# A change to a kernel

A Trainium2 kernel in raw Bass. Each change is traced through the code before it is run; then its result is given, and at the end why.

## The inputs

From the reference program:

~~~python
D_MODEL = 1024
BATCH = 1
SEQ = 256
DEPTH = 2
GRID_W = 64
CTX_LEN = 256
N_HEADS = 8
N_KV_HEADS = 2
HEAD_DIM = 64
GROUP = N_HEADS // N_KV_HEADS
WINDOW = 128
BLOCK = 128
ROPE_BASE = 10000.0
ROPE_FREQS = HEAD_DIM // 4
CONF_W = 256
CONF_K = 31
SC_W = 256
SC_K = 3
FN_W = 256
FN_GROUPS = 4
FN_GROUP_W = FN_W // FN_GROUPS
N_BRANCH = 4
Q_W = N_HEADS * HEAD_DIM
KV_W = N_KV_HEADS * HEAD_DIM
IN_SIZES = (Q_W, KV_W, KV_W, 2 * CONF_W, SC_W, SC_W, SC_W, FN_W, N_BRANCH * D_MODEL)
IN_W = Q_W + 2 * KV_W + 2 * CONF_W + 3 * SC_W + FN_W + N_BRANCH * D_MODEL
D_FF = 2816
FFN_K = 3
EPS = 1e-6
NEG_INF = -1e30
kernel_name = "hybrid_parallel_mixer_dit_block"
_drawn_inputs = setup_inputs
def setup_inputs(seed: int = 0) -> dict:
    key = jax.random.key(seed)
    ks = jax.random.split(key, 25)
    D = D_MODEL
    def nrm(k, shape, s):
        return jax.random.normal(k, shape, jnp.float32) * s
    return {
        "x": nrm(ks[0], (BATCH, SEQ, D), 1.0),
        "c": nrm(ks[1], (BATCH, D), 1.0),
        "ctx": nrm(ks[2], (BATCH, CTX_LEN, D), 1.0),
        "c_ctx": nrm(ks[3], (D,), 1.0),
        "w_ada": nrm(ks[4], (DEPTH, D, 6 * D), 0.5 * D ** -0.5),
        "b_ada": nrm(ks[5], (DEPTH, 6 * D), 0.02),
        "g_mix": 1.0 + nrm(ks[6], (DEPTH, D), 0.02),
        "w_in": nrm(ks[7], (DEPTH, D, IN_W), D ** -0.5),
        "attn_sink": nrm(ks[8], (DEPTH, N_HEADS), 1.0),
        "conf_dw_w": nrm(ks[9], (DEPTH, CONF_K, CONF_W), CONF_K ** -0.5),
        "conf_dw_b": nrm(ks[10], (DEPTH, CONF_W), 0.02),
        "conf_ln_g": 1.0 + nrm(ks[11], (DEPTH, CONF_W), 0.02),
        "conf_ln_b": nrm(ks[12], (DEPTH, CONF_W), 0.02),
        "sc_w": nrm(ks[13], (DEPTH, SC_K, SC_W), SC_K ** -0.5),
        "w_br_attn": nrm(ks[14], (DEPTH, Q_W, D), Q_W ** -0.5),
        "w_br_conf": nrm(ks[15], (DEPTH, CONF_W, D), CONF_W ** -0.5),
        "w_br_sconv": nrm(ks[16], (DEPTH, SC_W, D), SC_W ** -0.5),
        "w_br_fourier": nrm(ks[17], (DEPTH, FN_W, D), FN_W ** -0.5),
        "w_out": nrm(ks[18], (DEPTH, D, D), D ** -0.5),
        "g_ffn": 1.0 + nrm(ks[19], (DEPTH, D), 0.02),
        "w_up": nrm(ks[20], (DEPTH, D, 2 * D_FF), D ** -0.5),
        "ffn_dw_w": nrm(ks[21], (DEPTH, FFN_K, D_FF), FFN_K ** -0.5),
        "ffn_dw_b": nrm(ks[22], (DEPTH, D_FF), 0.02),
        "w_down": nrm(ks[23], (DEPTH, D_FF, D), D_FF ** -0.5),
        "g_final": 1.0 + nrm(ks[24], (D,), 0.02),
    }
def setup_inputs(seed=0):
    import zlib
    import numpy as np
    out = dict(_drawn_inputs(seed))
    spreads = {}
    factors = {'ctx': 3.307,
     'g_mix': 4.827,
     'attn_sink': 8.0,
     'conf_dw_b': 64.0,
     'conf_ln_g': 200.0,
     'conf_ln_b': 200.0,
     'g_ffn': 20.199,
     'ffn_dw_b': 29.533,
     'g_final': 23.077}
    for name, (base, spread) in spreads.items():
        noise = np.random.default_rng([zlib.crc32(name.encode()), seed]).standard_normal(out[name].shape)
        drawn = base * np.exp(spread * noise) if base else spread * noise
        out[name] = __import__('jax').numpy.asarray(drawn.astype(out[name].dtype))
    for name, factor in factors.items():
        out[name] = (out[name] * factor).astype(out[name].dtype)
    return out
~~~

## The kernel

This version passes the check below. Parts that the changes do not touch are left out, as marked.

~~~python
from contextlib import ExitStack
import concourse.bass as bass
from concourse import mybir
F32 = mybir.dt.float32
F32R = mybir.dt.float32r
BF16 = mybir.dt.bfloat16
ALU = mybir.AluOpType
ACT = mybir.ActivationFunctionType
AX = mybir.AxisListType
P = 128
D = 1024
DEPTH = 2
SEQ = 256
CTX = 256
KD = D // P
N_HEADS = 8
HEAD = 64
Q_W, KV_W = 512, 128
CONF_W, CONF_K = 256, 31
SC_W, SC_K = 256, 3
FN_W = 256
D_FF = 2816
HALF_FF = D_FF // 2 // P
EPS = 1e-6
NT = SEQ + CTX
# ... lines 26 to 31 stand in the diff
ADA_L = ADA_A + ADA_B
PHASES = [("in", 18, 8), ("fn", 8, 10), ("sc", 8, 10), ("at", 12, 8), ("cf", 8, 10), ("out", 8, 8),
          ("up0", 22, 8), ("dn0", 8, HALF_FF), ("up1", 22, 8), ("dn1", 8, HALF_FF)]
START, SIZE, LEN = {}, [], {}
for _name, _count, _tiles in PHASES:
    START[_name] = len(SIZE)
    LEN[_name] = _count
    SIZE += [_tiles] * _count
PER_LAYER = len(SIZE)
# ... lines 41 to 54 left out
FILLS = []
# ... lines 56 to 59 left out
PLACE = {_f: _p for _p, _f in enumerate(FILLS)}
# ... lines 61 to 80 left out
    _at += _n
NMAT = _at
SQUARED = {1: 0, 2: 8, 3: 16, 4: 23}
SUMMED = {1: 0, 2: 7, 3: 14, 4: 20}
MEAN_IN, SPREAD_IN = 5, 10
def normed(r, s):
    return (2 * r if r < 4 else 7) + s + 1
class Step:
    def __init__(self, n, idx, i=None):
        self.n, self.idx, self.i = n, idx, i
        self.slot = n % SLOTS
    def up(self, base, per=4):
        return base if self.i is None else base + per * self.i
    def filled(self, item, ahead=0):
        p = PLACE[(item, self.n + ahead)]
        per = 0 if self.i is None else (PLACE[(item, self.n + ahead + SLOTS)] - p) * 16 // SLOTS
        return p % SLOTS, self.up(16 * (p // SLOTS + 1), per)
def walk(eng, layer, name, step, lead=0, skip=0, keep=0):
    first, count = layer * PER_LAYER + START[name], LEN[name]
    if lead:
        skip = max(skip, -(-lead // SLOTS))
    groups = (count - keep) // SLOTS
    if groups - skip < 2:
        skip = groups = 0
    for idx in range(lead, min(skip * SLOTS, count)):
        step(Step(first + idx, idx))
    if groups:
        with eng.Fori(skip, groups) as i:
            for j in range(SLOTS):
                step(Step(first + j, j, i))
        lead = 0
    for idx in range(max(lead, groups * SLOTS), count):
        step(Step(first + idx, idx))
def program(nc, io):
    ctx = ExitStack()
    with ctx:
        base = -(-nc.sbuf_base // 32) * 32
        top = [base]
        def at(name, shape, dt, offset):
            return nc.alloc_sbuf_tensor_at(name, [P] + shape, dt, offset=offset)
        def place(name, shape, dt=F32):
            size = 4
            for s in shape:
                size *= s
            offset = top[0]
            top[0] += -(-size // 32) * 32
            return at(name, shape, dt, offset)
        SLOT = HALF_FF * P
        raw = place("raw", [SLOTS, SLOT])
        w_hi = place("w_hi", [SLOTS, SLOT], F32R)
        w_lo = place("w_lo", [SLOTS, SLOT], F32R)
        sum_off = top[0]
        ada_sum = place("ada_sum", [2, KD * P])
        X = place("X", [KD, NT])
        h_off = top[0]
        h_hi = place("h_hi", [KD, NT], F32R)
        h_lo = place("h_lo", [KD, NT], F32R)
# ... lines 138 to 143 left out
        q_off = top[0]
# ... lines 145 to 149 left out
        t_off = top[0]
        prob2 = place("prob", [2, NT])
        probT = place("probT", [2, NT])
        sqb = place("sqb", [NT])
# ... lines 154 to 158 left out
        mod = place("mod", [2, ADA_L, 2])
        gsc = place("gsc", [2, 2, KD])
        nsink = place("nsink", [DEPTH * N_HEADS])
        small = place("small", [2, 6, 2])
        band = at("band", [3, P], BF16, top[0])
# ... lines 164 to 169 stand in the diff
        mg_lo = at("mg_lo", [KD, NT], F32R, y_off + 4 * KD * NT)
        assert y_off + 4 * NT * 2 * HALF_FF <= t_off
# ... lines 172 to 177 stand in the diff
        cx = at("cx", [2, 2, SEQ + 2], F32, y_off + 4 * 18 * NT)
# ... lines 179 to 184 stand in the diff
        x_g = at("x_g", [KD, SEQ], F32, h_off)
        y_out = at("y_out", [2, D], F32, h_off + 4 * KD * NT)
        psA = [ctx.enter_context(nc.psum_tensor(f"psA{b}", [P, 512], F32)) for b in range(4)]
        psB = [ctx.enter_context(nc.psum_tensor(f"psB{b}", [P, 512], F32)) for b in range(4)]
        def reduce_bank(n):
            if n < START["fn"]:
                return psB[0]
            return psB[n % 2 + (2 if START["cf"] <= n < START["out"] else 0)]
# ... lines 193 to 198 stand in the diff
        def mix_bank(layer, n):
            return psB[1] if layer and n % 2 else psB[3]
        def turn_bank(layer, half):
            return psB[0 if layer else half]
# ... lines 203 to 206 left out
        def sem(name):
            return ctx.enter_context(nc.semaphore(name))
        raw_full = [sem(f"raw_full{s}") for s in range(SLOTS)]
        first_in = [sem(f"first_in{c}") for c in range(KD)]
        first_mm, first_row, first_turn, first_mod, wide_zero = map(sem, (
# ... lines 212 to 217 stand in the diff
        head_done, rest_done = sem("head_done"), sem("rest_done")
        chunk_done = sem("chunk_done")
        evac = sem("evac")
        ada_acc, reduced = sem("ada_acc"), sem("ada_reduced")
        folded, v_mm, v_done, spread, sq_last, half_done, x_half = map(sem, (
            "folded", "v_mm", "v_done", "spread", "sq_last", "half_done", "x_half"))
        tap_pool = sem("tap_pool")
        csil_done, nsink_done, mod_done, gsc_done = map(sem, ("csil_done", "nsink_done", "mod_done", "gsc_done"))
        sq_done, sq_sum, stat, root, inv, ht, h_head, h_rest = map(sem, (
            "sq_done", "sq_sum", "stat", "root", "inv", "ht", "h_head", "h_rest"))
        pads, rot, rope, fc_mm, fc, fn_mm, fn_head, fn_rest = map(sem, (
            "pads", "rot", "rope", "fc_mm", "fc", "fn_mm", "fn_head", "fn_rest"))
        sc_step, sc_head, sc_rest, sigd = map(sem, ("sc_step", "sc_head", "sc_rest", "sigd"))
        s_mm, negm, expd, den, pn, t_mm, pt, o_mm, o_head, o_rest = map(sem, (
            "s_mm", "negm", "expd", "den", "pn", "t_mm", "pt", "o_mm", "o_head", "o_rest"))
        tap, ln_mean, ln_xc, ln_sq, ln_var, ln_root, ln_inv, ln_n, ln_silu, ln_head, ln_rest = map(sem, (
            "tap", "ln_mean", "ln_xc", "ln_sq", "ln_var", "ln_root", "ln_inv", "ln_n", "ln_silu", "ln_head",
            "ln_rest"))
        m_sum, m_head, m_rest = map(sem, ("m_sum", "m_head", "m_rest"))
        cv, silu, hid_head, hid_rest, fin = map(sem, ("cv", "silu", "hid_head", "hid_rest", "fin"))
        fin_act, x_scaled, x_scaled_last, rows = map(sem, ("fin_act", "x_scaled", "x_scaled_last", "rows"))
# ... lines 239 to 277 left out
        block = ctx.enter_context(nc.Block())
        @block.sync
        def _(sp):
            sp.dma_start(vec[:, :], io["vec"]).then_inc(vecs_in, 16)
            def slot_free(p, shift=0):
                if p >= SLOTS:
                    item, m = FILLS[p - SLOTS]
                    if item == "w":
                        sp.wait_ge(rest_done, m + 1 + shift)
                    else:
                        sp.wait_ge(ada_acc, ADA_STEPS[m])
            def load_ada(a):
                p = PLACE[("ada", a)]
                slot_free(p)
                sp.dma_start(raw[:, p % SLOTS, 0:KD * P], io["w_ada"][a]).then_inc(raw_full[p % SLOTS], 16)
            for j in range(4):
                sp.dma_start(X[:, 2 * j:2 * j + 2, :], io["x"][:, 2 * j:2 * j + 2, :]).then_inc(x_full[j], 16)
            sp.dma_start(mat[:, 0:MAT["rot"]], io["mat"][:, 0:MAT["rot"]]).then_inc(mats_in, 16)
            for c in range(KD):
                for n in ([0, 1], [2], [3])[c] if c < 3 else []:
                    sp.dma_start(raw[:, n, 0:KD * P], io["w_in0"][n]).then_inc(raw_full[n], 16)
                if c >= FIRST_SLOTS:
                    sp.wait_ge(first_mm, c - FIRST_SLOTS + 1)
                sp.dma_start(ada_first[:, c % FIRST_SLOTS, :, :].rearrange("p k n -> p (k n)"), io["w_first"][c])\
                    .then_inc(first_in[c], 16)
            sp.dma_start(mat[:, MAT["rot"]:NMAT], io["mat"][:, MAT["rot"]:NMAT]).then_inc(mats_late, 16)
            sp.dma_start(acc[:, 0, 0:2 * P], io["band"]).then_inc(band_in, 16)
            for layer in range(DEPTH):
                for name, _, tiles in PHASES:
                    src = io[f"w_{name}{layer}"]
                    def load(st):
# ... lines 309 to 313 left out
                        if st.i is None:
                            sp.dma_start(dst, src[st.idx]).then_inc(raw_full[p % SLOTS], 16)
                            if st.n - AHEAD in ADA_AT:
                                load_ada(ADA_AT[st.n - AHEAD])
                        else:
                            sp.dma_start(dst, src[bass.ds(st.up(st.idx), 1)].rearrange("a p n -> p (a n)"))\
                                .then_inc(raw_full[p % SLOTS], 16)
                    walk(sp, layer, name, load, skip=LEN[name] if layer == 0 or name == "in" else 0)
                    if layer == 0 and name == "cf":
                        sp.wait_ge(chunk_done, START["fn"] + 1)
                        sp.wait_ge(tap, CONF_K)
                        sp.wait_ge(tap_pool, POOL_STEPS)
                        sp.wait_ge(o_mm, NB[0])
                        sp.wait_ge(evac, START["at"] + LEN["at"])
                        sp.dma_start(x_in[:, :, :], io["x"]).then_inc(x_again, 16)
            for piece in range(4):
                side, t = divmod(piece, 2)
                sp.wait_ge((fin, fin_act)[t], side + 1)
                sp.dma_start(io["out"][t, :, 512 * side:512 * side + 512], y_out[:, t, 512 * side:512 * side + 512])\
                    .then_inc(stored, 16)
            sp.wait_ge(stored, 16 * 4)
        @block.gpsimd
        def _(pool):
# ... lines 337 to 340 left out
            for layer in range(DEPTH):
                if layer:
                    pool.wait_ge(chunk_done, PER_LAYER)
# ... lines 344 to 347 left out
                n0 = layer * PER_LAYER
# ... lines 349 to 370 left out
                for j in range(CONF_K):
# ... lines 372 to 378 left out
                    pool.tensor_scalar(part, src, w, 0.0, ALU.mult, ALU.add).then_inc(tap_pool, 1)
                    pool.wait_ge(tap_pool, c0 + 2 * j + 1)
                    pool.tensor_tensor(dst, dst, part, ALU.add).then_inc(tap_pool, 1)
                def add(n, idx, o, src):
                    pool.wait_ge(evac, n + idx + 1)
                    dst = branch_sum(layer, o)
                    pool.tensor_tensor(dst, dst, src[:, 0:T], ALU.add).then_inc(m_sum, 1)
# ... lines 386 to 392 left out
                for f in range(2):
                    p0 = HALF_FF * (2 * layer + f)
                    def hidden_rest(st):
                        if st.idx % 2:
                            pair, b = st.idx // 2, (st.idx // 2) % 2
                            pool.wait_ge(hid_head, st.up(p0 + pair + 1, 2))
                            dst = hid_lo[:, bass.ds(st.up(pair, 2), 1), 0:T].rearrange("p a t -> p (a t)")
# ... lines 400 to 405 stand in the diff
                pool.tensor_scalar(x_g[:, kk, :], X[:, kk, 0:SEQ], V("g_final", kk), 0.0, ALU.mult, ALU.add)\
                    .then_inc(x_scaled, 1)
        @block.tensor
        def _(pe):
            def product(out, st, tile, hi, lo, first, last):
                w0 = w_hi[:, st.slot, tile * P:(tile + 1) * P]
                w1 = w_lo[:, st.slot, tile * P:(tile + 1) * P]
                pe.matmul(out, w0, hi, start=first, stop=False)
                pe.matmul(out, w0, lo, start=False, stop=False)
# ... lines 415 to 421 stand in the diff
                    mm = product(out, st, kk, h_hi[:, kk, 0:T], h_lo[:, kk, 0:T], kk == 0, kk == KD - 1)
                return mm
            def first_product(c):
                pe.wait_ge(first_in[c], 16)
# ... lines 426 to 449 left out
            def reduce_in_front(st):
                if st.i is None and st.n in REDUCE:
                    pe.wait_ge(evac, st.n - SLOTS + 1)
                    reduce_group(REDUCE[st.n], reduce_bank(st.n))
# ... lines 454 to 459 stand in the diff
                for st in sts:
                    begin(st)
                splits = [slice(0, T)] if r is None else [slice(SEQ * s, SEQ * (s + 1)) for s in range(T // SEQ)]
                for s, cols in enumerate(splits):
                    for kk in range(count):
                        if r is not None and s == 0 and norm_streams(r) > 1:
                            if kk == 2:
                                mean_square(r, 1)
                            if kk == 5:
                                spread_inverse(r, 1)
                        pe.wait_ge(ready[0], ready[1] + count * s + kk + 1)
                        for st in sts:
                            mm = product(psA[st.slot][:, cols], st, kk, hi[:, kk, cols], lo[:, kk, cols],
                                         kk == 0, kk == count - 1)
                            if kk == count - 1 and s == len(splits) - 1:
                                mm.then_inc(chunk_done, 1)
# ... lines 476 to 493 left out
            def mean_square(r, s):
                if s:
                    pe.wait_ge(root, normed(r, 0))
                for last, squares in enumerate((sqa, sqb)):
                    if last:
                        pe.wait_ge(sq_last, normed(r, s) - 2)
                    else:
                        pe.wait_ge(sq_sum, SUMMED[r] + 6 + s)
                    for b in range(2 * s, 2 * s + 2):
                        mm = pe.matmul(psB[0][:, b:b + 1], squares[:, b * P:(b + 1) * P], M("mean")[:, 0:1],
                                       start=(not last and b == 2 * s), stop=bool(last), skip_group_check=True)
                mm.then_inc(stat, 1)
            def spread_inverse(r, s):
                pe.wait_ge(inv, normed(r, s))
                for b in range(2 * s, 2 * s + 2):
                    mm = pe.matmul(spread_bank[s][:, b * P:(b + 1) * P], root_col[:, b:b + 1].to_broadcast([P, P]),
                                   M("ident"), start=True, stop=True)
                mm.then_inc(spread, 1)
            def norm_stat(r):
                mean_square(r, 0)
                spread_inverse(r, 0)
# ... lines 515 to 543 left out
            for layer in range(DEPTH):
                n0 = layer * PER_LAYER
# ... lines 546 to 569 left out
                for idx in range(AHEAD if layer else FIRST_LEAD, LEN["in"]):
# ... lines 571 to 576 left out
                    cols = NT if both_streams else T
# ... lines 578 to 731 left out
                def project(st):
# ... lines 733 to 738 left out
                    for kk in range(KD):
                        mm = product(psA[st.slot][:, 0:T], st, kk, mg_hi[:, kk, 0:T], mg_lo[:, kk, 0:T],
                                     kk == 0, kk == KD - 1)
                    mm.then_inc(chunk_done, 1)
# ... lines 743 to 760 stand in the diff
                    def lower(st):
                        if st.idx >= KD - 2 and T == NT and f == 1:
                            if st.idx == KD - 1:
                                last_pair(st, hid_hi, hid_lo, HALF_FF, 2)
                            return
# ... lines 766 to 770 left out
                        mm.then_inc(chunk_done, 1)
# ... lines 772 to 803 left out
        def _(act):
            def head(st, tiles):
                if st.i is None and st.n + AHEAD >= TOTAL:
                    return
                r, full = st.filled("w", AHEAD)
                act.wait_ge(raw_full[r], full)
                if st.n >= 1:
                    act.wait_ge(chunk_done, st.up(st.n))
                s = (st.n + AHEAD) % SLOTS
                act.activation(w_hi[:, s, 0:tiles * P], raw[:, r, 0:tiles * P], ACT.Copy).then_inc(head_done, 1)
            def size(st, layer, name):
                return SIZE[START[name]] if st.i is not None else SIZE[(st.n + AHEAD) % PER_LAYER]
            def early_table(func):
                act.activation(spare[:, 0:1], V("one", 0), func)
            def square(count, o, T, direct, before):
# ... lines 819 to 823 left out
                act.activation((sqa if direct else sqb)[:, 0:T], src, ACT.Square).then_inc(sq_done, 1)
            def last_squares(r, written):
# ... lines 826 to 828 left out
                act.activation(sqb[:, 0:SEQ], X[:, KD - 1, 0:SEQ], ACT.Square).then_inc(sq_last, 1)
            def stream_square(r, o, s, written):
                cols = slice(SEQ * s, SEQ * (s + 1))
# ... lines 832 to 835 left out
            def norm_root(r, s):
                act.wait_ge(stat, normed(r, s))
                act.activation(root_col[:, 2 * s:2 * s + 2], psB[0][:, 2 * s:2 * s + 2], ACT.Sqrt,
                               bias=V("eps", 0)).then_inc(root, 1)
            def last_pair(name, r, st6, st7, layer):
                head(st6, size(st6, layer, name))
                square(8 * r + 5, 5, NT, False, (evac, st6.n))
                early_table(ACT.Sqrt)
                stream_square(r, 6, 0, (x_half, 2 * r - 1))
                stream_square(r, 7, 0, (x_half, 2 * r))
# ... lines 846 to 853 stand in the diff
                    for kk in range(KD):
                        if norm_streams(r) > 1 and s == 0 and kk == 2:
                            stream_square(r, 7, 1, (evac, START["up0"] if r == 1 else PER_LAYER))
                        if norm_streams(r) > 1 and s == 0 and kk == 5:
                            norm_root(r, 1)
                        shifted_head(layer, which, s, kk)
            def shifted_head(layer, which, s, kk):
                cols = slice(s * SEQ, (s + 1) * SEQ)
                act.wait_ge(ht, 16 * (2 * layer + which) + KD * s + kk + 1)
                act.activation(h_hi[:, kk, cols], tmp[kk % 2][:, cols], ACT.Identity,
                               bias=mod[:, layer, 24 * which + kk, s:s + 1]).then_inc(h_head, 1)
# ... lines 865 to 871 left out
            for kk in range(KD):
# ... lines 873 to 877 left out
                act.activation(buf[:, 0:NT], X[:, kk, 0:NT], ACT.Square).then_inc(first_sq, 1)
# ... lines 879 to 883 left out
            for c in range(KD):
# ... lines 885 to 890 left out
                for s in range(2):
                    cols = slice(s * SEQ, (s + 1) * SEQ)
# ... lines 893 to 895 left out
            for layer in range(DEPTH):
                n0 = layer * PER_LAYER
# ... lines 898 to 942 left out
                def share(k):
                    b = b0 + k
                    for half in range(2):
                        act.wait_ge(den, 2 * b + 2)
                        act.activation(prob2[:, half, 0:wide(layer, k)], prob2[:, half, 0:wide(layer, k)], ACT.Copy,
                                       scale=small[:, b % 2, 4, half:half + 1]).then_inc(pn, 1)
# ... lines 949 to 1001 left out
                for idx in range(LEN["at"]):
# ... lines 1003 to 1010 left out
                    if idx == 7:
                        act.wait_ge(ln_var, layer + 1)
                        act.activation(sqb[:, 0:T], psB[0][:, 0:T], ACT.Sqrt, bias=V("eps", 0),
                                       scale=float(D // CONF_W)).then_inc(ln_root, 1)
                    if idx == 8:
                        for c in range(2):
                            act.wait_ge(ln_n, 2 * layer + c + 1)
                            act.activation(acc[:, c, 0:T], acc[:, c, 0:T], ACT.Silu, bias=V("ln_b", 2 * layer + c),
                                           scale=V("ln_g", 2 * layer + c)).then_inc(ln_silu, 1)
                        for c in range(2):
                            act.wait_ge(ln_silu, 2 * layer + c + 1)
                            act.activation(yc_hi[:, c, 0:T], acc[:, c, 0:T], ACT.Copy).then_inc(ln_head, 1)
                    if part < 2:
                        act.wait_ge(chunk_done, st.n + 1)
# ... lines 1025 to 1030 left out
                for idx in range(LEN["cf"]):
                    gate("cf", 3)(Step(n0 + START["cf"] + idx, idx))
                merged_head(KD - 1)
                def squares(name, r):
                    def step(st):
# ... lines 1036 to 1043 stand in the diff
                    for st in sts[:-2] if T == NT else sts:
                        squares(name, r)(st)
                    if T == NT:
                        last_pair(name, r, sts[-2], sts[-1], layer)
                all_squares("out", 2 * layer + 1)
                norm(layer, 1)
                for f in range(2):
                    p0 = HALF_FF * (2 * layer + f)
                    def hidden_head(n, pair, b):
                        act.wait_ge(evac, n)
# ... lines 1054 to 1067 stand in the diff
                            act.wait_ge(evac, st.up(st.n))
                            act.activation(tmp[b][:, 0:T], tmp[b][:, 0:T], ACT.Silu).then_inc(silu, 1)
                    walk(act, layer, f"up{f}", lift, skip=1 if layer else LEN["up0"], keep=AHEAD)
                    hidden_head(n0 + START[f"dn{f}"], HALF_FF - 1, (HALF_FF - 1) % 2)
# ... lines 1072 to 1076 left out
            act.wait_ge(inv, normed(2 * DEPTH, 0))
            for side in range(2):
                act.wait_ge(rows, 2 * side + 2)
                act.activation(y_out[:, 1, 512 * side:512 * side + 512], row_bank[2 * side + 1][:, :], ACT.Copy,
                               scale=root_col[:, 1:2]).then_inc(fin_act, 1)
        @block.vector
        def _(dve):
            def rest(st, tiles):
                if st.i is None and st.n + AHEAD >= TOTAL:
                    return
                s = (st.n + AHEAD) % SLOTS
                r, _ = st.filled("w", AHEAD)
                dve.wait_ge(head_done, st.up(st.n + AHEAD + 1))
                dve.tensor_tensor(w_lo[:, s, 0:tiles * P], raw[:, r, 0:tiles * P],
                                  w_hi[:, s, 0:tiles * P].bitcast(F32), ALU.subtract).then_inc(rest_done, 1)
            def size(st, name):
                return SIZE[START[name]] if st.i is not None else SIZE[(st.n + AHEAD) % PER_LAYER]
# ... lines 1094 to 1119 left out
            def read_mod(g, bank):
# ... lines 1121 to 1124 left out
                ps = bank[:, 0:2 * KD].rearrange("p (v c) -> p v c", v=2)
# ... lines 1126 to 1145 left out
            def add_square(count, T):
                r, o = divmod(count, 8)
                if 0 < o < 7:
# ... lines 1149 to 1151 left out
                    dve.tensor_tensor(sqa[:, 0:T], sqa[:, 0:T], sqb[:, 0:T], ALU.add).then_inc(sq_sum, 1)
            def add_stream_square(r, s):
                cols = slice(SEQ * s, SEQ * (s + 1))
                dve.wait_ge(sq_done, SQUARED[r] + 7 + s)
                dve.wait_ge(sq_sum, SUMMED[r] + 5 + s)
                dve.tensor_tensor(sqa[:, cols], sqa[:, cols], sqb[:, cols], ALU.add).then_inc(sq_sum, 1)
            def stream_residual(r, st, s):
                cols = slice(SEQ * s, SEQ * (s + 1))
                if s:
                    dve.wait_ge(chunk_done, st.n + 1)
# ... lines 1162 to 1172 left out
                add_stream_square(r, 0)
                stream_residual(r, st7, 0)
                inverse_root(r, 0)
                stream_residual(r, st6, 1)
# ... lines 1177 to 1191 stand in the diff
                                rest(st7, size(st7, name))
                            if kk == 2:
                                add_stream_square(r, 1)
                                stream_residual(r, st7, 1)
# ... lines 1196 to 1199 left out
                        if kk >= 1:
                            shifted_rest(layer, which, s, kk - 1)
            def scaled(layer, which, s, kk):
                r, cols = 2 * layer + which, slice(s * SEQ, (s + 1) * SEQ)
# ... lines 1204 to 1210 stand in the diff
                dve.scalar_tensor_tensor(h_lo[:, kk, cols], tmp[kk % 2][:, cols], mod[:, layer, 24 * which + kk, s:s + 1],
                                         h_hi[:, kk, cols].bitcast(F32), ALU.add, ALU.subtract).then_inc(h_rest, 1)
            dve.wait_ge(vecs_in, 16)
            dve.tensor_scalar(nsink[:, :], vec[:, VEC["sink"]:VEC["sink"] + DEPTH * N_HEADS], -1.0, None, ALU.mult)\
# ... lines 1215 to 1228 left out
            dve.wait_ge(spread, 2)
            for c in range(KD):
                dve.wait_ge(first_turn, c + 1)
                dve.tensor_scalar(mod[:, 0, c, :], psB[2][:, 0:2], V("b_ada", c), None, ALU.add)
                dve.tensor_scalar(gsc[:, 0, :, c], psB[2][:, 2:4], first_bias[:, c:c + 1], V("g_mix", c),
                                  ALU.add, ALU.mult).then_inc(first_mod, 1)
# ... lines 1235 to 1237 left out
                for s in range(2):
                    cols = slice(s * SEQ, (s + 1) * SEQ)
                    dve.scalar_tensor_tensor(tmp[c % 2][:, cols], X[:, c, cols], gsc[:, 0, s, c:c + 1],
                                             spread_bank[s][:, cols], ALU.mult, ALU.mult).then_inc(ht, 1)
                for s in range(2):
                    cols = slice(s * SEQ, (s + 1) * SEQ)
# ... lines 1244 to 1248 left out
            for layer in range(DEPTH):
                n0 = layer * PER_LAYER
# ... lines 1251 to 1255 left out
                for idx in range(LEN["in"]):
# ... lines 1257 to 1263 left out
                    ps = psA[st.slot]
# ... lines 1265 to 1352 left out
                def branch(name, b, place=None):
                    def step(st):
# ... lines 1355 to 1378 left out
                        ps = (psB[st.n % 2] if b == 3 else mix_bank(layer, st.n))[:, 0:T]
# ... lines 1380 to 1448 left out
                def residual(name, which, r, ada_col):
                    def step(st):
# ... lines 1451 to 1453 left out
                        dve.wait_ge(chunk_done, st.up(st.n + 1))
                        o = st.up(st.idx)
                        for s in range(S):
                            bank = psA[st.slot]
                            cols = slice(s * SEQ, (s + 1) * SEQ)
                            old = x_in if layer == 0 and name == "out" else X
                            if st.i is None:
                                dst, src = X[:, st.idx, cols], old[:, st.idx, cols]
                                g = mod[:, layer, ada_col + st.idx, s:s + 1]
                            else:
                                dst = X[:, bass.ds(o, 1), cols].rearrange("p a t -> p (a t)")
                                src = dst
# ... lines 1466 to 1471 stand in the diff
                if layer == 0:
                    dve.wait_ge(x_again, 16)
                def all_residuals(name, r, ada_col):
                    sts = [Step(n0 + START[name] + idx, idx) for idx in range(LEN[name])]
                    for st in sts[:-2] if T == NT else sts:
                        residual(name, 1, r, ada_col)(st)
                    if T == NT:
                        last_pair(name, r, sts[-2], sts[-1])
                all_residuals("out", 2 * layer + 1, 16)
                norm(layer, 1)
# ... lines 1482 to 1491 stand in the diff
                            t3, p3 = both(tmp[b][:, 0:T], T), both(ps, T)
                            dve.wait_ge(cv, st.up(c0 + 1, 4))
                            dve.scalar_tensor_tensor(t3[:, :, 1:SEQ], p3[:, :, 0:SEQ - 1], Vd("ffn_w", st.up(w, 6)),
                                                     t3[:, :, 1:SEQ], ALU.mult, ALU.add).then_inc(cv, 1)
                            dve.wait_ge(cv, st.up(c0 + 2, 4))
                            dve.scalar_tensor_tensor(t3[:, :, 0:SEQ - 1], p3[:, :, 1:SEQ],
                                                     Vd("ffn_w", st.up(w + 2, 6)), t3[:, :, 0:SEQ - 1],
                                                     ALU.mult, ALU.add).then_inc(evac, 1)
                        else:
                            dve.wait_ge(silu, st.up(p0 + pair + 1, 2))
                            if st.i is not None or pair >= 2:
                                dve.wait_ge(hid_rest, st.up(p0 + pair - 1, 2))
                            dve.tensor_tensor(sig[b][:, 0:T], ps, tmp[b][:, 0:T], ALU.mult).then_inc(evac, 1)
# ... lines 1505 to 1521 left out
def constants():
# ... lines 1523 to 1542 left out
    scale = 1.0 / np.sqrt(SEQ * 64)
# ... lines 1544 to 1556 left out
def kernel(**inputs):
# ... lines 1558 to 1562 left out
        kk, mm = w.shape
# ... lines 1564 to 1576 left out
    def put(name, cols, off=0):
# ... lines 1578 to 1598 left out
    for layer in range(DEPTH):
        w = a["w_in"][layer]
        at = np.cumsum([0, Q_W, KV_W, KV_W, 2 * CONF_W, SC_W, SC_W, SC_W, FN_W])
# ... lines 1602 to 1614 left out
        up = tiles(a["w_up"][layer]).reshape(2, 2, HALF_FF, KD, P, P)
# ... lines 1616 to 1625 left out
~~~

## The check

Each version is built for the chip and then run in the instruction-level simulator with its race detector on. The run must end, and the outputs must be finite and agree with the reference within bounds. A version can fail by a data race, a semaphore race, a deadlock, NaN or inf, wrong values, a read of memory that it has not written, or a refusal by the build. The simulator fills memory that was never written with NaN and refuses most reads of bytes that still belong to an earlier tile.

## Change 1, to the kernel above

~~~diff
--- before.py
+++ after.py
@@ -26,6 +26,7 @@
 PAD = (CONF_K - 1) // 2
 SLOTS = 4
 AHEAD = 3
+BARE = SEQ + 2
 TAPS = 2 * CONF_K
 POOL_STEPS = 2 * CONF_K
 ADA_A, ADA_B = 16, 32
@@ -164,6 +165,7 @@
         top[0] += 2 * 3 * P
         root_col = place("root_col", [NT // P])
         spare = place("spare", [1])
+        lead_shift = place("lead_shift", [AHEAD])
         ada_part = place("ada_part", [2, P * KD // 32])
         assert top[0] <= nc.sbuf_usable_end, (top[0], nc.sbuf_usable_end)
         mg_hi = at("mg_hi", [KD, NT], F32R, y_off)
@@ -172,6 +174,9 @@
         hid_hi = at("hid_hi", [HALF_FF, NT], F32R, y_off)
         hid_lo = at("hid_lo", [HALF_FF, NT], F32R, y_off + 4 * HALF_FF * NT)
         x_in = at("x_in", [KD, NT], F32, q_off)
+        bare_hi = at("bare_hi", [KD, BARE], F32R, q_off)
+        bare_lo = at("bare_lo", [KD, BARE], F32R, q_off + 4 * KD * BARE)
+        assert q_off + 8 * KD * BARE <= t_off
         ada_first = at("ada_first", [FIRST_SLOTS, KD, 2 * P], F32, y_off)
         assert y_off + 4 * FIRST_SLOTS * KD * 2 * P <= q_off + 4 * 5 * NT
         pc = at("pc", [2, NT], F32, y_off + 4 * 16 * NT)
@@ -179,6 +184,8 @@
         tmp = [at(f"tmp{b}", [NT], F32, t_off + 4 * NT * b) for b in range(2)]
         sig = [at(f"sig{b}", [NT], F32, t_off + 4 * NT * (2 + b)) for b in range(2)]
         qsig = [q[:, b, :] for b in range(2)]
+        inverse_row = sqb[:, SEQ:NT]
+        lead_row = [tmp[0][:, SEQ:NT], sig[0][:, SEQ:NT], tmp[1][:, SEQ:NT]]
         gtmp = [at(f"gtmp{b}", [NT], F32, sum_off + 4 * NT * b) for b in range(2)]
         gsig = [at(f"gsig{b}", [NT], F32, sum_off + 4 * NT * (2 + b)) for b in range(2)]
         assert 4 * NT * 4 <= 4 * 2 * KD * P
@@ -193,6 +200,7 @@
         spread_bank = [psB[3], psB[0]]
         out_bank = psB[2]
         last_bank = [psB[2], psB[1]]
+        lead_bank = [psB[1], psB[2], psA[(PER_LAYER + START["up0"] + 2) % SLOTS]]
         row_bank = [psB[1], psB[2], psB[3], psA[0]]
         def gate_bank(layer, n):
             return psA[2 * layer + n % 2]
@@ -212,6 +220,8 @@
             "first_mm", "first_row", "first_turn", "first_mod", "wide_zero"))
         first_sq, first_sum = sem("first_sq"), sem("first_sum")
         mats_late = sem("mats_late")
+        bare_head, bare_rest, inverse_in, lead_shifted, lead_scaled = map(sem, (
+            "bare_head", "bare_rest", "inverse_in", "lead_shifted", "lead_scaled"))
         x_full = [sem(f"x_full{j}") for j in range(4)]
         mats_in, vecs_in, x_again, stored = map(sem, ("mats_in", "vecs_in", "x_again", "stored"))
         band_in, band_done, gated = map(sem, ("band_in", "band_done", "gated"))
@@ -400,6 +410,14 @@
                             src = hid_hi[:, bass.ds(st.up(pair, 2), 1), 0:T].rearrange("p a t -> p (a t)")
                             pool.tensor_tensor(dst, sig[b][:, 0:T], src.bitcast(F32), ALU.subtract)\
                                 .then_inc(hid_rest, 1)
+                    if layer and f == 0:
+                        for n in range(n0 + START["up0"] + AHEAD, n0 + START["up0"] + 2 * AHEAD):
+                            p = PLACE[("w", n)]
+                            pool.wait_ge(head_done, n + 1)
+                            pool.wait_ge(rest_done, n)
+                            pool.tensor_tensor(w_lo[:, n % SLOTS, 0:KD * P], raw[:, p % SLOTS, 0:KD * P],
+                                               w_hi[:, n % SLOTS, 0:KD * P].bitcast(F32), ALU.subtract)\
+                                .then_inc(rest_done, 1)
                     walk(pool, layer, f"up{f}", hidden_rest)
             for kk in range(KD - 1):
                 pool.wait_ge(evac, PER_LAYER + START["dn1"] + kk + 1)
@@ -415,7 +433,8 @@
                 return pe.matmul(out, w1, hi, start=False, stop=last)
             def begin(st):
                 pe.wait_ge(rest_done, st.up(st.n + 1))
-                if st.n >= SLOTS:
+                free = st.i is None and st.n - PER_LAYER - START["up0"] in (SLOTS, SLOTS + 1)
+                if st.n >= SLOTS and not free:
                     pe.wait_ge(evac, st.up(st.n - SLOTS + 1))
             def from_h(st, T, out):
                 for kk in range(KD):
@@ -454,6 +473,21 @@
             def reduction_read(st, late=0):
                 if st.i is None and st.n - late in REDUCE:
                     pe.wait_ge(mod_done, POS[REDUCE[st.n - late]] + 1)
+            def bare_lead(r):
+                sts = [Step(PER_LAYER + START["up0"] + j, j) for j in range(AHEAD)]
+                for st in sts:
+                    begin(st)
+                for kk in range(KD):
+                    if kk == 1:
+                        mean_square(r, 0)
+                    if kk == 3:
+                        spread_inverse(r, 0)
+                    pe.wait_ge(bare_rest, kk + 2)
+                    for st in sts:
+                        mm = product(lead_bank[st.idx][:, 0:BARE], st, kk, bare_hi[:, kk, :], bare_lo[:, kk, :],
+                                     kk == 0, kk == KD - 1)
+                        if kk == KD - 1:
+                            mm.then_inc(chunk_done, 1)
             def lead(layer, name, T, count, hi, lo, ready, r=None):
                 first = layer * PER_LAYER + START[name]
                 sts = [Step(first + j, j) for j in range(AHEAD)]
@@ -743,18 +777,25 @@
                     reduction_read(st, 1)
                 lead(layer, "out", T, KD, mg_hi, mg_lo, (m_rest, 8 * layer))
                 walk(pe, layer, "out", project, lead=AHEAD)
-                if layer:
-                    norm_stat(2 * layer + 1)
                 for f in range(2):
                     def lift(st):
                         reduce_in_front(st)
                         begin(st)
-                        from_h(st, T, psA[st.slot][:, 0:T]).then_inc(chunk_done, 1)
+                        if layer and f == 0 and st.idx == AHEAD:
+                            for kk in range(KD):
+                                pe.wait_ge(h_rest, 48 + kk + 1)
+                                mm = product(psA[st.slot][:, 0:T], st, kk, h_hi[:, kk, 0:T], h_lo[:, kk, 0:T],
+                                             kk == 0, kk == KD - 1)
+                            mm.then_inc(chunk_done, 1)
+                        else:
+                            from_h(st, T, psA[st.slot][:, 0:T]).then_inc(chunk_done, 1)
                         reduction_read(st, 1)
                     straight = LEN["up0"] if layer == 0 else 0
                     if f == 0:
-                        lead(layer, "up0", T, KD, h_hi, h_lo, (h_rest, 16 * (2 * layer + 1)),
-                             2 * layer + 1)
+                        if layer:
+                            bare_lead(2 * layer + 1)
+                        else:
+                            lead(layer, "up0", T, KD, h_hi, h_lo, (h_rest, 16), 1)
                         walk(pe, layer, "up0", lift, lead=AHEAD, skip=straight)
                     else:
                         walk(pe, layer, "up1", lift, skip=straight)
@@ -846,8 +887,35 @@
                 norm_root(r, 0)
                 head(st7, size(st7, layer, name))
                 stream_square(r, 6, 1, (evac, st6.n + 1))
+            def bare_shift():
+                act.wait_ge(gsc_done, 3)
+                for c in range(SEQ, BARE):
+                    op = act.activation(bare_hi[:, :, c:c + 1].rearrange("p k o -> p (k o)"), mod[:, 1, 24:24 + KD, 0],
+                                        ACT.Copy)
+                op.then_inc(bare_head, 1)
+            def bare(o):
+                act.activation(bare_hi[:, o, 0:SEQ], X[:, o, 0:SEQ], ACT.Copy, scale=gsc[:, 1, 0, o:o + 1])\
+                    .then_inc(bare_head, 1)
+            def covered_norm():
+                up = PER_LAYER + START["up0"]
+                norm_root(3, 0)
+                head(Step(up, 0), KD)
+                act.wait_ge(spread, normed(3, 0))
+                act.activation(inverse_row, spread_bank[0][:, 0:SEQ], ACT.Copy).then_inc(inverse_in, 1)
+                for kk in range(KD):
+                    if kk == 6:
+                        head(Step(up + 1, 1), KD)
+                    shifted_head(1, 1, 0, kk)
+                for j in range(AHEAD):
+                    act.wait_ge(chunk_done, up + j + 1)
+                    act.activation(lead_shift[:, j:j + 1], lead_bank[j][:, SEQ:SEQ + 1], ACT.Copy)\
+                        .then_inc(lead_shifted, 1)
+                head(Step(up + 2, 2), KD)
             def norm(layer, which):
                 r = 2 * layer + which
+                if r == 3:
+                    covered_norm()
+                    return
                 if norm_streams(r) == 1:
                     norm_root(r, 0)
                 for s in range(norm_streams(r) - (r == 2)):
@@ -1036,8 +1104,14 @@
                         head(st, size(st, layer, name))
                         if st.idx:
                             square(8 * r + st.idx - 1, st.idx - 1, T, st.idx == 1, (evac, st.n))
+                            if r == 3:
+                                if st.idx == 1:
+                                    bare_shift()
+                                bare(st.idx - 1)
                         if st.idx == KD - 1:
                             last_squares(r, (evac, st.n + 1))
+                            if r == 3:
+                                bare(KD - 1)
                     return step
                 def all_squares(name, r):
                     sts = [Step(n0 + START[name] + idx, idx) for idx in range(LEN[name])]
@@ -1054,14 +1128,20 @@
                         dst = hid_hi[:, bass.ds(pair, 1), 0:T].rearrange("p a t -> p (a t)")
                         act.activation(dst, sig[b][:, 0:T], ACT.Copy).then_inc(hid_head, 1)
                     def lift(st):
-                        head(st, size(st, layer, f"up{f}"))
+                        covered = layer and f == 0 and st.i is None and st.idx < AHEAD
+                        if not covered:
+                            head(st, size(st, layer, f"up{f}"))
                         pair, b = st.idx // 2, (st.idx // 2) % 2
                         if st.idx % 2 == 0:
                             if st.i is not None or st.idx:
                                 hidden_head(st.up(st.n), st.up(pair - 1, 2), 1 - b)
-                            act.wait_ge(chunk_done, st.up(st.n + 1))
+                            if covered:
+                                act.wait_ge(lead_scaled, 2 * st.idx + 2)
+                            else:
+                                act.wait_ge(chunk_done, st.up(st.n + 1))
                             act.wait_ge(evac, st.up(st.n - 2))
-                            act.activation(tmp[b][:, 0:T], psA[st.slot][:, 0:T], ACT.Identity,
+                            act.activation(tmp[b][:, 0:T], lead_row[st.idx] if covered else psA[st.slot][:, 0:T],
+                                           ACT.Identity,
                                            bias=Vd("ffn_b", st.up(p0 + pair, 2)),
                                            scale=Vd("ffn_w", st.up(3 * (p0 + pair) + 1, 6))).then_inc(cv, 1)
                         else:
@@ -1177,15 +1257,32 @@
             def inverse_root(r, s):
                 dve.wait_ge(root, normed(r, s))
                 dve.reciprocal(root_col[:, 2 * s:2 * s + 2], root_col[:, 2 * s:2 * s + 2]).then_inc(inv, 1)
+            def bare_rest_of(o):
+                dve.wait_ge(bare_head, o + 2)
+                dve.scalar_tensor_tensor(bare_lo[:, o, 0:SEQ], X[:, o, 0:SEQ], gsc[:, 1, 0, o:o + 1],
+                                         bare_hi[:, o, 0:SEQ].bitcast(F32), ALU.mult, ALU.subtract)\
+                    .then_inc(bare_rest, 1)
+            def bare_shift_rest():
+                dve.wait_ge(bare_head, 1)
+                for c in range(SEQ, BARE):
+                    op = dve.tensor_tensor(bare_lo[:, :, c:c + 1].rearrange("p k o -> p (k o)"), mod[:, 1, 24:24 + KD, 0],
+                                           bare_hi[:, :, c:c + 1].rearrange("p k o -> p (k o)").bitcast(F32),
+                                           ALU.subtract)
+                op.then_inc(bare_rest, 1)
             def norm(layer, which):
                 r = 2 * layer + which
                 name = "dn1" if r == 2 else "out"
+                if r == 3:
+                    bare_rest_of(KD - 1)
                 st7 = Step(START[name] + KD - 1, KD - 1)
                 if norm_streams(r) == 1:
                     inverse_root(r, 0)
                 dve.wait_ge(gsc_done, r)
                 for s in range(norm_streams(r) - (r == 2)):
-                    dve.wait_ge(spread, normed(r, s))
+                    if r == 3:
+                        dve.wait_ge(inverse_in, 1)
+                    else:
+                        dve.wait_ge(spread, normed(r, s))
                     for kk in range(KD + 1):
                         if norm_streams(r) > 1 and s == 0:
                             if kk == 1:
@@ -1204,7 +1301,8 @@
                 if kk >= 2:
                     dve.wait_ge(h_rest, 16 * r + KD * s + kk - 1)
                 dve.scalar_tensor_tensor(tmp[kk % 2][:, cols], X[:, kk, cols], gsc[:, which, s, kk:kk + 1],
-                                         spread_bank[s][:, cols], ALU.mult, ALU.mult).then_inc(ht, 1)
+                                         inverse_row if r == 3 else spread_bank[s][:, cols],
+                                         ALU.mult, ALU.mult).then_inc(ht, 1)
             def shifted_rest(layer, which, s, kk):
                 r, cols = 2 * layer + which, slice(s * SEQ, (s + 1) * SEQ)
                 dve.wait_ge(h_head, 16 * r + KD * s + kk + 1)
@@ -1466,6 +1564,10 @@
                                 g = mod[:, layer, bass.ds(o + ada_col, 1), s:s + 1].rearrange("p a b -> p (a b)")
                             op = dve.scalar_tensor_tensor(dst, bank[:, cols], g, src, ALU.mult, ALU.add)
                         op.then_inc(evac, 1)
+                        if r == 3 and st.idx:
+                            if st.idx == 1:
+                                bare_shift_rest()
+                            bare_rest_of(st.idx - 1)
                         if layer == 0:
                             ada_behind(st)
                     return step
@@ -1482,10 +1584,21 @@
                 for f in range(2):
                     p0 = HALF_FF * (2 * layer + f)
                     def lift(st):
-                        rest(st, size(st, f"up{f}"))
                         pair, b = st.idx // 2, (st.idx // 2) % 2
-                        ps = psA[st.slot][:, 0:T]
-                        dve.wait_ge(chunk_done, st.up(st.n + 1))
+                        if layer and f == 0 and st.i is None and st.idx < AHEAD:
+                            ps = lead_row[st.idx]
+                            dve.wait_ge(chunk_done, st.n + 1)
+                            dve.wait_ge(lead_shifted, st.idx + 1)
+                            dve.tensor_tensor(ps, lead_bank[st.idx][:, 0:SEQ], inverse_row, ALU.mult)\
+                                .then_inc(lead_scaled, 1)
+                            dve.wait_ge(lead_scaled, 2 * st.idx + 1)
+                            dve.tensor_scalar(ps, ps, lead_shift[:, st.idx:st.idx + 1], None, ALU.add)\
+                                .then_inc(lead_scaled, 1)
+                            dve.wait_ge(lead_scaled, 2 * st.idx + 2)
+                        else:
+                            rest(st, size(st, f"up{f}"))
+                            ps = psA[st.slot][:, 0:T]
+                            dve.wait_ge(chunk_done, st.up(st.n + 1))
                         if st.idx % 2 == 0:
                             w = 3 * p0 + 3 * pair
                             c0 = 2 * p0 + 2 * pair
~~~

### Trace

**Step 1. The hunks, in order.**
- Constants: `BARE = SEQ + 2` = 258.
- `lead_shift` [3] is placed, 32 bytes.
- `bare_hi`, `bare_lo` [8, 258] F32R lie over `q_off`, with an assert against `t_off`.
- `inverse_row` is the upper half of `sqb`. `lead_row` is the upper halves of `tmp[0]`, `sig[0]`, `tmp[1]`.
- `lead_bank` is psB[1], psB[2] and psA[(up0+2)%4].
- Five semaphores: `bare_head`, `bare_rest`, `inverse_in`, `lead_shifted`, `lead_scaled`.
- Pool: for layer 1 up0 it makes `w_lo` for three tiles and increments `rest_done`.
- PE `begin`: no `evac` wait for up0 idx 4 and 5 of layer 1. `bare_lead` replaces `norm_stat` plus `lead`. Lift idx 3 waits `h_rest` per kk.
- ACT: `bare_shift`, `bare`, `covered_norm`; the lift skips `head` for idx 0..2 and reads `lead_row`.
- DVE: `bare_rest_of`, `bare_shift_rest`; norm r=3 reads `inverse_row`; lift idx 0..2 skips `rest` and scales the lead banks.

Below, U stands for PER_LAYER + START["up0"].

**Step 2. Memory of the bare operands.** Size is 2·4·8·258 = 16512 bytes from `q_off`; the assert bounds it. Could old q-region data still be in use? The first write is `bare_shift` at out idx 1, after a `square` that is passed `(evac, st.n)`. That count covers out idx 0, whose chunk needed `m_rest`, so the merge is past. Columns 256 and 257 get the shift, columns 0..255 get X·gsc. All 258 columns are written in both tensors before the matmul. `rearrange("p k o -> p (k o)")` with o of size 1 is one stride of 258, a legal free step within dim-0 partitions.

**Step 3. `bare_head` and `bare_rest` counts.** ACT: shift gives 1, `bare(o)` gives o+2, and `bare(7)` gives 9. DVE `bare_rest_of(o)` waits `bare_head` o+2 and brings `bare_rest` to o+2. PE kk=0 waits 2 (shift and o=0), kk=7 waits 9. DVE's `bare_rest_of(KD - 1)` opens its norm; ACT's `bare(KD - 1)` follows `last_squares`. No cycle: neither needs PE's lead, only the out chunks. The counts agree.

**Step 4. Does `bare_lead` stall?** At kk=1 it runs `mean_square`, needing the squares of all eight tiles; at kk=3 `spread_inverse` needs `inv`. ACT's `norm_root(3, 0)` and DVE's `inverse_root` need only `stat` and `root`. ACT's `head(Step(up, 0), KD)` needs chunk_done ≥ U, the out chunks. At kk=6 `head(Step(up + 1, 1))` needs U+1, which PE reaches without any h tile. There is no circular wait.

**Step 5. PSUM banks.** The leads write psB[1], psB[2] and psA[(U+2)%4]; the mean goes to psB[0] and the spread to `spread_bank[0]` = psB[3]. ACT copies column 256 of each lead bank after chunk_done U+j+1, and DVE reads columns 0..255 only after `lead_shifted` idx+1. The two readers never meet in one bank. Idx 4 and 5 use psA slots U%4 and (U+1)%4, which leads 0 and 1 did not touch; their last readers are the out evacuations, covered by idx 3's wait evac ≥ U. So the `free` exemption is sound. Idx 6 reuses the third lead's bank and still waits evac U+3. The banks hold.

**Step 6. `lead_row` and `inverse_row`.** In layer 1 T is 256, as `lead_row` and the printed `0:T` uses show, so the upper halves are idle in norm r=3 and the up0 lifts. `inverse_in` orders ACT's copy before DVE's `scaled`; `lead_scaled` 2·idx+1 and 2·idx+2 order DVE against itself and then ACT. Algebra: inv·W(gx) + W·shift, which is the shifted norm through W. Closed.

**Step 7. Who makes each `w_lo`, and in what order does `rest_done` rise?** DVE's out steps idx 0..7 make tiles up to U+2, leaving `rest_done` at U+3. Pool makes n = U+3, U+4, U+5:

`pool.wait_ge(head_done, n + 1)`, `pool.wait_ge(rest_done, n)`, `.then_inc(rest_done, 1)`.

DVE skips idx 0..2 and at idx 3 runs `rest(st, ...)` for U+6, incrementing the same semaphore. Tile totals match: U+6 after Pool, U+7 after DVE. Pool's `rest_done` wait orders DVE's earlier increments before Pool's. Is Pool's last increment ordered before DVE's for U+6?

**Step 8. Every wait on the path to DVE's U+6 increment.**
- DVE's own wait in `rest`: `head_done` ≥ U+7. Nothing about `rest_done`.
- ACT issues that head in lift idx 3: it waits `raw_full` for U+6 and chunk_done ≥ U+3. U+3 means the three bare leads, whose `begin` needs rest_done ≤ U+3, all DVE's.
- The raw load of U+6: `slot_free` waits `rest_done` m+1 for the fill four places before. With only weight fills there that is U+2, value U+3, again DVE's. The body of `load` and the fill list are left out in part, but the wait printed in `slot_free` is on that fill.
- DVE lift idx 0..2 wait chunk_done U+1..U+3, `lead_shifted`, `lead_scaled`, `cv`, `silu`. ACT's side waits `lead_scaled` and `evac`. `hid_rest`, the Pool semaphore, is waited on only for `pair >= 2`, from idx 5.
- In idx 3 DVE runs `rest` before its wait for chunk_done U+4, so PE's dependence on Pool's U+3 tile does not reach it either.

DVE's bare idx 3 depends on a walk call that is left out; ACT's has `skip=1 if layer`, four bare steps, and the idx<AHEAD guard needs bare steps too. Whether idx 3 is bare or not, `rest` stands first.

Nothing orders Pool's three increments with DVE's increment for U+6.

**Step 9. What an early increment does.** ACT finishes head U+5 after the third `lead_shifted`, making head_done U+6. Pool may still be on U+4 or U+5 (1024 two-input elements each; the Trainium skill's GPSIMD page puts such work at about 2.6 cycles per element). If DVE finishes U+6 first:
- `rest_done` reaches U+6 with tile U+5 unfinished. PE's `begin` for idx 5 waits `rest_done` ≥ U+6, so Pool's increment for U+5 or DVE's for U+6 can meet it, and PE could read a half-written `w_lo`.
- Pool slower still: the wait for U+4 at idx 3 can be met the same way.
- Sync's `slot_free` for U+9 waits U+6 and could overwrite the raw slot that Pool is reading.

In the likely timing Pool ends first, as DVE has three lifts to do. Values would then be right, but order by duration is not order by semaphore. The kernel before had DVE as sole incrementer of `rest_done`, where queue order kept the count meaningful. That property is gone.

**Step 10. Remaining places.** Pool's `w_lo` slot reuse: head n's chunk_done wait covers PE's last read of that slot. Operands are SBUF only, legal for Pool. `h_rest` 48+kk+1 matches 16·r with r=3. `lead_shift` growth is 32 bytes. No further fault.

**Step 11. Forecast.** One fault stands: `rest_done` takes unordered increments from Pool (U+3..U+5) and DVE (U+6 on), and PE and sync waits at U+4..U+6 can be met by either. It exists on every schedule as a missing order, so the race detector should report it as a semaphore race before any wrong value shows. The residual doubt is whether left-out lines add an order.

Verdict before the run: it fails with a semaphore race (chance of passing: 22 in 100).

### Result

The version failed with a semaphore race.

~~~text
SemaphoreRace: DVE (I-13602) increments semaphore 137:rest_done from 190 to 191 and is not ordered after SP (I-14023)'s wait for it >= 188, which can be met by Pool (I-1478) (incremented it to 188) and also by this update: on hardware the wait may pass after either.
~~~

## Trying a fix

Steps 7 and 8 found this fault. With U = 184, Pool's 188 is tile U+3 and DVE's 190 to 191 is tile U+6; SP's wait for 188 is one counter's reader. DVE needs a wait for 190, Pool's last value, before that increment.

~~~diff
--- before.py
+++ after.py
@@ -1597,4 +1597,6 @@
                             dve.wait_ge(lead_scaled, 2 * st.idx + 2)
                         else:
+                            if layer and f == 0 and st.i is None and st.idx == AHEAD:
+                                dve.wait_ge(rest_done, st.n + AHEAD)
                             rest(st, size(st, f"up{f}"))
                             ps = psA[st.slot][:, 0:T]
~~~

At idx 3 `st.n + AHEAD` is 187 + 3 = 190, so DVE's increment follows all three of Pool's, and every wait for 188 to 190 counts only earlier ones. No cycle arises: Pool's last tile needs head_done 190, which ACT gives inside `covered_norm`, before any lift. The wait rests on idx 3 being a bare step, likely since bare steps come in fours. A second fault in the new lead, such as a reuse of `tmp`, may have been hidden. Chance of passing: 84 in 100.

The patched version passed the check.

The pass confirms the added order in this run; the patched version was not run on a chip. That DVE's idx 3 is a bare step was guessed from left-out lines, and the pass bears it out: otherwise the new wait would not be built. The patch cures the fault. It gives up DVE's `rest` for tile 190 beside Pool's last tiles. A semaphore of Pool's own, with the readers changed, would keep that overlap. No run showed a fault over `tmp`.

## Why change 1 failed

The message rests on this rule: where a wait can be met by either of two updates, the later one must be ordered after the wait or after the increments it counted. Before the change DVE alone raised `rest_done`, so its queue order gave that.

By the code a chip is exposed too: were DVE first, SP could refill `raw` under Pool, or PE's `begin` could pass with `w_lo` unfinished (timing not run).

The trace in hindsight. Steps 7 and 8 decided it: two incrementers, and no wait on DVE's path that needs Pool. Step 11's range U+4..U+6 is 188..190 and contains the reported SP wait; step 9's example for sync was the later one, U+6.

False: step 1, "no `evac` wait for up0 idx 4 and 5". Step 5 repeats the slip: its bank argument holds, but it judges the `free` exemption as if this version took it. PE's walk had lead 3 and skip 0, hence skip 1; idx 4 and 5 ran inside `Fori` with `st.i` set, so `free` was never true and both waited for `evac` U+1 and U+2. The patched version leaves that as it was, so its pass does not test the exemption.

Step 8 leaned on left-out load and fill lines; the message settles that they add no order.

To carry over. When part of a counted job moves to a second engine that raises the same semaphore, check for each wait on that count whether the other engine's next increment is ordered after the wait, or after the increments that the wait counts; either is enough. Check too whether a test on `st.i is None` is reached by a bare step at all.
